# A change to a kernel

A Trainium2 kernel in Tile. Each change is traced through the code before it is run; then its result is given, and at the end why.

## The inputs

From the reference program:

~~~python
D_MODEL = 1024
BATCH = 1
SEQ = 512
DEPTH = 2
N_EVEN = (DEPTH + 1) // 2
N_ODD = DEPTH // 2
ATTN_HEADS = 4
QK_DIM = 64
V_DIM = 2 * QK_DIM
ATTN_WIDTH = ATTN_HEADS * V_DIM
Q_BLOCK = 128
LRU_WIDTH = D_MODEL // 2
LRU_HEADS = 4
LRU_HEAD_DIM = LRU_WIDTH // LRU_HEADS
CONV_WIDTH = 4
LRU_C = 8.0
LRU_MIN_RAD = 0.9
LRU_MAX_RAD = 0.999
Q_COLS = ATTN_HEADS * 2 * QK_DIM
K_COLS = ATTN_HEADS * 2 * QK_DIM
V_COLS = ATTN_WIDTH
IN_COLS = Q_COLS + K_COLS + V_COLS + 2 * LRU_WIDTH
MIX_WIDTH = ATTN_WIDTH + LRU_WIDTH
FOURIER_GROUPS = 4
FOURIER_GROUP_DIM = D_MODEL // FOURIER_GROUPS
D_FF = -(-8 * D_MODEL // (3 * 256)) * 256
EPS = 1e-6
kernel_name = 'hybrid_diffattn_rglru_fnet_encoder'
_drawn_inputs = setup_inputs
def setup_inputs(seed: int = 0) -> dict:
    key = jax.random.key(seed)
    ks = jax.random.split(key, 24)
    f32 = jnp.float32
    D = D_MODEL
    nrm = lambda k, shape, s: jax.random.normal(k, shape, f32) * s
    gain = lambda k, shape: 1.0 + 0.05 * jax.random.normal(k, shape, f32)
    rad2 = jax.random.uniform(ks[20], (N_EVEN, 2, LRU_WIDTH), f32,
                              LRU_MIN_RAD ** 2, LRU_MAX_RAD ** 2)
    a0 = jnp.sqrt(rad2)
    return {
        'x': jax.random.normal(ks[0], (BATCH, SEQ, D), f32),
        'ln_mix_pre': gain(ks[1], (DEPTH, D)),
        'ln_mix_post': gain(ks[2], (DEPTH, D)),
        'ln_ffn_pre': gain(ks[3], (DEPTH, D)),
        'ln_ffn_post': gain(ks[4], (DEPTH, D)),
        'w_in': nrm(ks[5], (N_EVEN, D, IN_COLS), D ** -0.5),
        'w_mix_out': nrm(ks[6], (N_EVEN, MIX_WIDTH, D), MIX_WIDTH ** -0.5),
        'lambda_q1': nrm(ks[7], (N_EVEN, QK_DIM), 0.1),
        'lambda_k1': nrm(ks[8], (N_EVEN, QK_DIM), 0.1),
        'lambda_q2': nrm(ks[9], (N_EVEN, QK_DIM), 0.1),
        'lambda_k2': nrm(ks[10], (N_EVEN, QK_DIM), 0.1),
        'attn_subln': gain(ks[11], (N_EVEN, V_DIM)),
        'conv_w': nrm(ks[12], (N_EVEN, CONV_WIDTH, LRU_WIDTH), CONV_WIDTH ** -0.5),
        'conv_b': nrm(ks[13], (N_EVEN, LRU_WIDTH), 0.01),
        'lru_w_a': nrm(ks[14], (N_EVEN, 2, LRU_HEADS, LRU_HEAD_DIM, LRU_HEAD_DIM), LRU_HEAD_DIM ** -0.5),
        'lru_b_a': nrm(ks[15], (N_EVEN, 2, LRU_WIDTH), 0.01),
        'lru_w_i': nrm(ks[16], (N_EVEN, 2, LRU_HEADS, LRU_HEAD_DIM, LRU_HEAD_DIM), LRU_HEAD_DIM ** -0.5),
        'lru_b_i': nrm(ks[17], (N_EVEN, 2, LRU_WIDTH), 0.01),
        'lru_lambda': jnp.log(a0) - jnp.log1p(-a0),
        'w_fourier_out': nrm(ks[18], (N_ODD, D, D), D ** -0.5),
        'w_ffn_gate': nrm(ks[19], (DEPTH, D, D_FF), D ** -0.5),
        'w_ffn_up': nrm(ks[21], (DEPTH, D, D_FF), D ** -0.5),
        'w_ffn_down': nrm(ks[22], (DEPTH, D_FF, D), D_FF ** -0.5),
    }
def setup_inputs(seed=0):
    import zlib
    import numpy as np
    out = dict(_drawn_inputs(seed))
    spreads = {}
    factors = {'lambda_q2': 5.371,
     'lambda_k2': 26.618,
     'lru_b_a': 51.938,
     'lru_b_i': 31.575,
     'lambda_q1': 64.0,
     'lambda_k1': 64.0}
    for name, (base, spread) in spreads.items():
        noise = np.random.default_rng([zlib.crc32(name.encode()), seed]).standard_normal(out[name].shape)
        drawn = base * np.exp(spread * noise) if base else spread * noise
        out[name] = __import__('jax').numpy.asarray(drawn.astype(out[name].dtype))
    for name, factor in factors.items():
        out[name] = (out[name] * factor).astype(out[name].dtype)
    return out
~~~

## The kernel

This version passes the check below.

~~~python
import math
from contextlib import ExitStack
import numpy as np
import concourse.bass as bass
import concourse.tile as tile
from concourse import mybir
from concourse._compat import with_exitstack
from concourse.masks import make_identity
F32 = mybir.dt.float32
F32R = mybir.dt.float32r
AF = mybir.ActivationFunctionType
ALU = mybir.AluOpType
AX = mybir.AxisListType
P = 128
D = 1024
S = 512
NT = S // P
KD = D // P
DFF = 2816
NF = DFF // P
HEADS = 4
QK = 64
EPS = 1e-6
LAM_INIT = 0.2
LRU_C = 8.0
NTILE = 33
NRAW = 3
@with_exitstack
def encoder_kernel(
    ctx: ExitStack,
    tc: tile.TileContext,
    x, ln_mix_pre, ln_mix_post, ln_ffn_pre, ln_ffn_post, w_in, w_mix_out,
    lambda_q1, lambda_k1, lambda_q2, lambda_k2, attn_subln, conv_w, conv_b,
    lru_w_a, lru_b_a, lru_w_i, lru_b_i, lru_lambda, w_fourier_out,
    w_ffn_gate, w_ffn_up, w_ffn_down, alibi, dft_pos, dft_ch,
    out,
):
    nc = tc.nc
    V, A, G, T = nc.vector, nc.scalar, nc.gpsimd, nc.tensor
    const = ctx.enter_context(tc.tile_pool(name="const", bufs=1))
    xpool = ctx.enter_context(tc.tile_pool(name="xpool", bufs=1))
    hpool = ctx.enter_context(tc.tile_pool(name="hpool", bufs=1))
    gpool = ctx.enter_context(tc.tile_pool(name="gpool", bufs=2))
    raws = ctx.enter_context(tc.tile_pool(name="raws", bufs=NRAW))
    tiles = ctx.enter_context(tc.tile_pool(name="tiles", bufs=NTILE))
    small = ctx.enter_context(tc.tile_pool(name="small", bufs=8))
    psum = ctx.enter_context(tc.tile_pool(name="psum", bufs=8, space=bass.MemoryType.PSUM))
    uid = [0]
    def nm(s):
        uid[0] += 1
        return f"{s}_{uid[0]}"
    def tile1k(name, dtype=F32):
        return tiles.tile([P, 1024], dtype, name=nm(name), tag="t")
    def pair(name, dtype=F32):
        t_ = tile1k(name, dtype)
        return t_[:, 0:S], t_[:, S:2 * S]
    def bank(name):
        return psum.tile([P, S], F32, name=nm(name), tag="ps")
    def sm(name, n=1):
        return small.tile([P, n], F32, name=nm(name), tag=f"sm{n}")
    def f(ap):
        return ap.bitcast(F32)
    def order_after(ins, others):
        for b in others:
            tc.add_manual_dep(
                ins.ins, b.ins.name,
                mybir.DependencyInfo(mybir.DependencyClass.NoSync, mybir.DependencyReason.DATA),
                reason="order",
            )
    sets = {"name": None, "prev": [], "cur": []}
    def act(out_, in_, func, name, **kw):
        ins = A.activation(out_, in_, func, **kw)
        if sets["name"] != name:
            sets.update(name=name, prev=sets["cur"], cur=[])
        order_after(ins, sets["prev"])
        sets["cur"].append(ins)
        return ins
    def split(hi, lo, src, lo_eng=V):
        A.copy(hi, src)
        lo_eng.tensor_tensor(out=lo, in0=src, in1=f(hi), op=ALU.subtract)
    def mm3(ps, l, r, start, stop):
        T.matmul(ps, lhsT=l[0], rhs=r[0], start=start, stop=False)
        T.matmul(ps, lhsT=l[0], rhs=r[1], start=False, stop=False)
        T.matmul(ps, lhsT=l[1], rhs=r[0], start=False, stop=stop)
    def gbc(ap, l, name, eng=G, after=None):
        g = gpool.tile([P, D], F32, name=nm(name), tag="g")
        d = eng.dma_start(g, ap[l:l + 1, :].broadcast_to([P, D]))
        if after is not None:
            order_after(d, [after])
        return g
    xt = [xpool.tile([P, D], F32, name=f"x{t}", tag=f"x{t}") for t in range(NT)]
    def load_x(t, n=1):
        for i in range(n):
            sl = slice(i * D // n, (i + 1) * D // n)
            nc.sync.dma_start(xt[t][:, sl], x[t * P:(t + 1) * P, sl])
    load_x(0, 2)
    g_pre0 = gbc(ln_mix_pre, 0, "gpre", nc.sync)
    units = []
    def unit_cols(ap, c0):
        return ("c", ap[:, c0:c0 + 256].rearrange("(kt p) f -> p kt f", p=P))
    def unit_rows(ap, r0):
        return ("r", ap[r0:r0 + 256, :].rearrange("(kt p) f -> p kt f", p=P))
    for u in (4, 5, 6, 7, "lru", 0, 2, 1, 3, 8, 9):
        if u == "lru":
            units.append(("l", None))
        else:
            units.append(unit_cols(w_in, u * 256))
    for u in (0, 2, 3, 1):
        units.append(unit_rows(w_mix_out, u * 256))
    def ffn_units(l):
        for u in range(NF // 2):
            units.append(unit_cols(w_ffn_gate[l], u * 256))
            units.append(unit_cols(w_ffn_up[l], u * 256))
        for u in range(NF // 2):
            units.append(unit_rows(w_ffn_down[l], u * 256))
    ffn_units(0)
    for u in range(4):
        units.append(unit_rows(w_fourier_out, u * 256))
    ffn_units(1)
    prepped = {}
    emitted = [0]
    consumed = [0]
    def prep_half():
        i = emitted[0]
        if i >= len(units):
            return
        kind, ap = units[i]
        halves = prepped.setdefault(i, [])
        h = len(halves)
        raw = raws.tile([P, 1024], F32, name=nm("raw"), tag="raw")
        if kind == "c":
            nc.sync.dma_start(raw.rearrange("p (k c) -> p k c", c=256), ap[:, 4 * h:4 * h + 4, :])
        elif kind == "r":
            nc.sync.dma_start(raw, ap[:, h, :])
        else:
            nc.sync.dma_start(raw.rearrange("p (dh j) -> p dh j", j=P),
                              (lru_w_a, lru_w_i)[h].rearrange("d h i j -> i (d h) j"))
        hi, lo = tile1k("whi", F32R), tile1k("wlo", F32R)
        split(hi, lo, raw)
        halves.append((hi, lo))
        if h:
            emitted[0] += 1
    def prep_one():
        prep_half()
        prep_half()
    def next_unit(ahead=3):
        i = consumed[0]
        consumed[0] += 1
        while emitted[0] <= i + ahead and emitted[0] < len(units):
            prep_one()
        return prepped.pop(i)
    def wcol(unit, kt, c0, n):
        hi, lo = unit[kt // 4]
        o = (kt % 4) * 256 + c0
        return hi[:, o:o + n], lo[:, o:o + n]
    ident = const.tile([P, P], F32, name="ident")
    make_identity(nc, ident)
    mhalf = const.tile([P, 4], F32, name="mhalf")
    V.memset(mhalf, -0.5)
    def inv_sqrt(m):
        r = sm("r")
        G.tensor_tensor(out=r, in0=m, in1=mhalf[:, 0:1], op=ALU.pow)
        return r
    def inv_rms(ssa, ssb, n):
        m0, m = sm("m"), sm("m")
        V.tensor_scalar(out=m0, in0=ssa, scalar1=n * EPS, scalar2=None, op0=ALU.add)
        V.tensor_scalar(out=m, in0=ssb, scalar1=m0, scalar2=1.0 / n, op0=ALU.add, op1=ALU.mult)
        return inv_sqrt(m)
    def pre_stats(t, junk):
        ss = [sm("ss"), sm("ss")]
        for h in range(2):
            A.activation(junk[h], xt[t][:, h * S:(h + 1) * S], AF.Square, accum_out=ss[h])
        return inv_rms(ss[0], ss[1], D)
    hn = {}
    def new_hn():
        hn["hi"] = hpool.tile([P, KD, S], F32R, name=nm("hnhi"), tag="hnhi")
        hn["lo"] = hpool.tile([P, KD, S], F32R, name=nm("hnlo"), tag="hnlo")
    def hns(kt, c0=0, n=S):
        return hn["hi"][:, kt, c0:c0 + n], hn["lo"][:, kt, c0:c0 + n]
    xn = {}
    def pre_norm(t, g):
        xs_ = pair("xn")
        r = pre_stats(t, xs_)
        for h in range(2):
            sl = slice(h * S, (h + 1) * S)
            V.scalar_tensor_tensor(out=xs_[h], in0=xt[t][:, sl], scalar=r, in1=g[:, sl], op0=ALU.mult, op1=ALU.mult)
        xn[t] = xs_
    def turn_x(t):
        for h, xh in enumerate(xn.pop(t)):
            pt = bank("pT")
            for k in range(4):
                T.transpose(pt[:, k * P:(k + 1) * P], xh[:, k * P:(k + 1) * P], ident)
            dst = slice(t * P, (t + 1) * P)
            pv = pt.rearrange("p (k c) -> p k c", c=P)
            split(hn["hi"][:, h * 4:h * 4 + 4, dst], hn["lo"][:, h * 4:h * 4 + 4, dst], pv)
    def post_norm(t, ps, g):
        ys = pair("y")
        ss = [sm("ss"), sm("ss")]
        for h in range(2):
            A.activation(ys[h], ps[h], AF.Square, accum_out=ss[h])
        r = inv_rms(ss[0], ss[1], D)
        for h in range(2):
            sl = slice(h * S, (h + 1) * S)
            y = ys[h]
            V.scalar_tensor_tensor(out=y, in0=ps[h], scalar=r, in1=g[:, sl], op0=ALU.mult, op1=ALU.mult)
            (G, V)[h].tensor_tensor(out=xt[t][:, sl], in0=xt[t][:, sl], in1=y, op=ALU.add)
    def proj_tok(ks, lhs, chunk, tail, finish, late=None, hook=None):
        ps = [[bank("pj"), bank("pj")] for _ in range(NT)]
        nk = len(ks)
        ws = {}
        ls = {}
        def w_of(i):
            if i not in ws:
                ws[i], ws[i + 1] = next_unit(3 if i + 2 < nk else 2)
            return ws[i]
        for i0 in range(0, nk - tail, chunk):
            for t in range(NT):
                for i in range(i0, i0 + chunk):
                    w = w_of(i)
                    if i not in ls:
                        ls[i] = lhs(ks[i])
                    for h in range(2):
                        mm3(ps[t][h], [a[:, t * P:(t + 1) * P] for a in ls[i]],
                            [b[:, h * S:(h + 1) * S] for b in w], i == 0, False)
                    if hook:
                        hook(i, t)
        for i in range(nk - tail, nk):
            w_of(i)
            ls[i] = lhs(ks[i])
        for t in range(NT):
            for h in range(2):
                for i in range(nk - tail, nk):
                    mm3(ps[t][h], [a[:, t * P:(t + 1) * P] for a in ls[i]],
                        [b[:, h * S:(h + 1) * S] for b in ws[i]], i == 0, i == nk - 1)
                if late and t >= 2 and h == 0:
                    late(t - 2)
            finish(t, ps[t])
        if late:
            deferred.extend((lambda: late(2), lambda: late(3)))
    deferred = []
    def col_tiles(unit_list, consume, halves):
        if halves:
            pss = [bank("pc") for _ in unit_list]
            for h in range(2):
                for (u, c), ps in zip(unit_list, pss):
                    for kt in range(KD):
                        mm3(ps[:, h * 256:(h + 1) * 256], wcol(u, kt, c, P), hns(kt, h * 256, 256), kt == 0, kt == KD - 1)
                    if deferred and (h == 1 or c == P):
                        deferred.pop(0)()
            for i, ps in enumerate(pss):
                consume(i, ps)
        else:
            for i, (u, c) in enumerate(unit_list):
                ps = bank("pc")
                for kt in range(KD):
                    mm3(ps, wcol(u, kt, c, P), hns(kt), kt == 0, kt == KD - 1)
                consume(i, ps)
    vs = []
    def make_v(t, between=None):
        ps = bank("pv")
        for j in range(2):
            if j and between:
                between()
            for kt in range(KD):
                mm3(ps[:, j * 256:(j + 1) * 256], hns(kt, t * P, P), wcol(uv[j], kt, 0, 256), kt == 0, kt == KD - 1)
        hl = pair("v", F32R)
        split(*hl, ps)
        vs.append(hl)
    new_hn()
    pre_norm(0, g_pre0)
    prep_half()
    turn_x(0)
    prep_half()
    load_x(1)
    pre_norm(1, g_pre0)
    prep_half()
    load_x(2)
    prep_half()
    load_x(3)
    uv = [next_unit(0), next_unit(0)]
    for t in range(2, NT):
        pre_norm(t, g_pre0)
    make_v(0, lambda: turn_x(1))
    turn_x(2)
    prep_one()
    make_v(1, lambda: turn_x(3))
    vecs = {}
    row0 = 0
    vrows = const.tile([P, P], F32, name="vrows")
    V.memset(vrows, 0.0)
    for name, ap in (
        ("cw", conv_w[0].rearrange("k (c p) -> (k c) p", p=P)),
        ("cb", conv_b[0].rearrange("(c p) -> c p", p=P)),
        ("ba", lru_b_a[0].rearrange("d (c p) -> (d c) p", p=P)),
        ("bi", lru_b_i[0].rearrange("d (c p) -> (d c) p", p=P)),
        ("lamv", lru_lambda[0].rearrange("d (c p) -> (d c) p", p=P)),
        ("subg", attn_subln[0].rearrange("(c p) -> c p", p=P)),
        ("g1", ln_mix_pre[1].rearrange("(c p) -> c p", p=P)),
    ):
        n = ap.shape[0]
        nc.sync.dma_start(vrows[row0:row0 + n, :], ap)
        vecs[name] = (row0, n)
        row0 += n
    lv = const.tile([P, 4, QK], F32, name="lv")
    for n, ap in enumerate((lambda_q1, lambda_k1, lambda_q2, lambda_k2)):
        nc.sync.dma_start(lv[:, n, :], ap[0:1, :].broadcast_to([P, QK]))
    uxr = [next_unit(1), next_unit(0)]
    xc, xcs = [None] * 4, [None] * 4
    vcols = const.tile([P, P], F32, name="vcols")
    cw, cb, ba, bi, lamv, subg, g1 = (vcols[:, r:r + n] for r, n in vecs.values())
    def turn_vecs():
        pvec = bank("pvec")
        T.transpose(pvec[:, 0:P], vrows, ident)
        V.tensor_copy(vcols, pvec[:, 0:P])
    xcp = [None] * 2
    def take_xr(c, ps):
        if c % 2 == 0:
            xcp[c // 2] = pair("xc")
        y = xcp[c // 2][c % 2]
        A.activation(y, ps, AF.Identity, bias=cb[:, c:c + 1], scale=cw[:, 8 + c:9 + c])
        for k, (o, i_) in ((0, (slice(2, S), slice(0, S - 2))), (1, (slice(1, S), slice(0, S - 1))), (3, (slice(0, S - 1), slice(1, S)))):
            V.scalar_tensor_tensor(out=y[:, o], in0=ps[:, i_], scalar=cw[:, k * 4 + c:k * 4 + c + 1], in1=y[:, o], op0=ALU.mult, op1=ALU.add)
        xc[c], xcs[c] = y, pair("xcs", F32R)
        split(*xcs[c], y)
    def make_xr(c):
        ps = bank("pxr")
        for kt in range(KD):
            mm3(ps, wcol(uxr[c // 2], kt, (c % 2) * P, P), hns(kt), kt == 0, kt == KD - 1)
        take_xr(c, ps)
    turn_vecs()
    make_xr(0)
    prep_one()
    make_xr(1)
    prep_one()
    lam2 = const.tile([P, 2], F32, name="lam2")
    lj = const.tile([P, QK], F32, name="lj")
    for m in range(2):
        V.tensor_tensor(out=lj, in0=lv[:, 2 * m, :], in1=lv[:, 2 * m + 1, :], op=ALU.mult)
        V.reduce_sum(out=lam2[:, m:m + 1], in_=lj, axis=AX.X)
    elam = const.tile([P, 2], F32, name="elam")
    act(elam, lam2, AF.Exp, "exp")
    nlam = const.tile([P, 1], F32, name="nlam")
    V.scalar_tensor_tensor(out=nlam, in0=elam[:, 0:1], scalar=LAM_INIT, in1=elam[:, 1:2], op0=ALU.add, op1=ALU.subtract)
    V.tensor_scalar(out=nlam, in0=nlam, scalar1=-1.0, scalar2=None, op0=ALU.mult)
    subg2 = const.tile([P, 1], F32, name="subg2")
    V.tensor_scalar(out=subg2, in0=subg, scalar1=1.0 - LAM_INIT, scalar2=None, op0=ALU.mult)
    n8 = [const.tile([P, 8], F32, name=f"n8_{i}") for i in range(6)]
    V.tensor_scalar(out=n8[0], in0=lamv, scalar1=-1.0, scalar2=None, op0=ALU.mult)
    V.tensor_tensor(out=n8[1], in0=lamv, in1=n8[0], op=ALU.max)
    act(n8[2], n8[1], AF.Exp, "exp", scale=-1.0)
    V.tensor_scalar(out=n8[3], in0=n8[2], scalar1=2.0, scalar2=None, op0=ALU.add)
    V.reciprocal(n8[3], n8[3])
    V.tensor_tensor(out=n8[3], in0=n8[2], in1=n8[3], op=ALU.mult)
    V.tensor_tensor(out=n8[4], in0=n8[3], in1=n8[3], op=ALU.mult)
    V.memset(n8[5], 2.0 / 19.0)
    for k in (17, 15, 13, 11, 9, 7, 5, 3, 1):
        V.tensor_tensor(out=n8[5], in0=n8[5], in1=n8[4], op=ALU.mult)
        V.tensor_scalar(out=n8[5], in0=n8[5], scalar1=2.0 / k, scalar2=None, op0=ALU.add)
    V.tensor_tensor(out=n8[5], in0=n8[5], in1=n8[3], op=ALU.mult)
    V.tensor_scalar(out=n8[0], in0=n8[0], scalar1=0.0, scalar2=None, op0=ALU.max)
    V.tensor_tensor(out=n8[5], in0=n8[5], in1=n8[0], op=ALU.add)
    cl = const.tile([P, 8], F32, name="cl")
    clh = const.tile([P, 8], F32, name="clh")
    V.tensor_scalar(out=cl, in0=n8[5], scalar1=-LRU_C, scalar2=None, op0=ALU.mult)
    V.tensor_scalar(out=clh, in0=cl, scalar1=0.5, scalar2=None, op0=ALU.mult)
    ulru = next_unit(0)
    gates = {}
    last_ix = [None]
    def make_gates(c):
        for d in range(2):
            g2 = pair("gate")
            for n, b_ in enumerate((ba, bi)):
                ps = bank("pg")
                o = (d * 4 + c) * P
                mm3(ps, [w[:, o:o + P] for w in ulru[n]], xcs[c], True, True)
                act(g2[n], ps, AF.Sigmoid, "sigmoid", bias=b_[:, d * 4 + c:d * 4 + c + 1])
            last_ix[0] = G.tensor_tensor(out=g2[1], in0=g2[1], in1=xc[c], op=ALU.mult)
            gates[d, c] = g2
    lru_ac = {}
    thp = {}
    def lru_decay(d, c):
        r, ix = gates[d, c]
        if d == 0:
            thp[c] = pair("th")
        j = d * 4 + c
        th = thp[c][d]
        act(th, r, AF.Tanh, "exp", scale=clh[:, j:j + 1])
        act(r, r, AF.Exp, "exp", scale=cl[:, j:j + 1])
        V.scalar_tensor_tensor(out=th, in0=r, scalar=1.0, in1=th, op0=ALU.add, op1=ALU.mult)
        V.tensor_scalar(out=r, in0=th, scalar1=1.0, scalar2=None, op0=ALU.add)
        V.scalar_tensor_tensor(out=th, in0=th, scalar=2.0, in1=th, op0=ALU.add, op1=ALU.mult)
        lru_ac[d, c] = (r, th, ix)
    hsum = [None] * 4
    def lru_root(d, c):
        a_, q, ix = lru_ac[d, c]
        act(q, q, AF.Sqrt, "sqrt", scale=-1.0)
        G.tensor_tensor(out=ix, in0=ix, in1=q, op=ALU.mult)
    def lru_scan(d, c):
        a_, q, u = lru_ac.pop((d, c))
        if d == 0:
            V.tensor_tensor_scan(out=u, data0=a_, data1=u, initial=0.0, op0=ALU.mult, op1=ALU.add)
            hsum[c] = u
        else:
            V.tensor_tensor_scan(out=u[:, ::-1], data0=a_[:, ::-1], data1=u[:, ::-1], initial=0.0, op0=ALU.mult, op1=ALU.add)
            G.tensor_tensor(out=hsum[c], in0=hsum[c], in1=u, op=ALU.add)
    qks = {}
    bias = {}
    def proj_qk(h0):
        qh = {}
        for z in range(2):
            u = next_unit(1)
            for h in (h0, h0 + 1):
                if z == 0:
                    bias[h] = tile1k("bias")
                    G.dma_start(bias[h][:, 0:896], alibi[h])
                ps = bank("pqk")
                for kt in range(KD):
                    mm3(ps, wcol(u, kt, (h - h0) * P, P), hns(kt), kt == 0, kt == KD - 1)
                    if kt == KD // 2 - 1:
                        yield
                qh[z, h] = pair("qk", F32R)
                split(*qh[z, h], ps)
                if z == 1:
                    qks[h] = (qh[0, h], qh[1, h])
                yield
    probs = {}
    sums = {}
    def scores(h, t):
        q_, k_ = qks[h]
        pr = pair("p")
        if t == 0:
            sums[h] = sm("sums", 8)
        s_ = sums[h]
        for m in range(2):
            sl = slice(m * QK, (m + 1) * QK)
            ps = bank("psc")
            mm3(ps, [a[sl, t * P:(t + 1) * P] for a in q_], [a[sl, :] for a in k_], True, True)
            mx = sm("mx")
            V.tensor_tensor_reduce(out=pr[m], in0=ps, in1=bias[h][:, 384 - t * P:384 - t * P + S],
                                   op0=ALU.add, op1=ALU.max, scale=1.0 / math.sqrt(QK), scalar=-3.0e38, accum_out=mx)
            V.tensor_scalar(out=mx, in0=mx, scalar1=-1.0, scalar2=None, op0=ALU.mult)
            act(pr[m], pr[m], AF.Exp, "exp", bias=mx, accum_out=s_[:, m * NT + t:m * NT + t + 1])
        c1 = sm("c1")
        V.reciprocal(c1, s_[:, NT + t:NT + t + 1])
        V.scalar_tensor_tensor(out=c1, in0=c1, scalar=nlam, in1=s_[:, t:t + 1], op0=ALU.mult, op1=ALU.mult)
        V.scalar_tensor_tensor(out=pr[0], in0=pr[1], scalar=c1, in1=pr[0], op0=ALU.mult, op1=ALU.add)
        probs[h, t] = pr[0]
    aT = {}
    def turn(h, t):
        a_ = probs.pop((h, t))
        if t % 2 == 0:
            aT[h] = [tile1k("aT", F32R).rearrange("p (k q) -> p k q", q=2 * P) for _ in range(2)]
        pT = bank("paT")
        for kt in range(4):
            T.transpose(pT[:, kt * P:(kt + 1) * P], a_[:, kt * P:(kt + 1) * P], ident)
        split(*[a[:, :, (t % 2) * P:(t % 2 + 1) * P] for a in aT[h]], pT.rearrange("p (k q) -> p k q", q=P))
    poT, oT, pos_, on = {}, {}, {}, {}
    def av(h, j):
        if j == 0:
            poT[h] = bank("poT")
        for kt in range(4):
            mm3(poT[h][:, j * 256:(j + 1) * 256], [b[:, h * P:(h + 1) * P] for b in vs[kt]], [a[:, kt, :] for a in aT[h]], kt == 0, kt == 3)
        if j == 1:
            oT[h] = pair("oT")
            A.copy(oT[h][0], poT[h])
    def norm_o(h):
        po = bank("po")
        for t in range(NT):
            T.transpose(po[:, t * P:(t + 1) * P], oT[h][0][:, t * P:(t + 1) * P], ident)
        o = oT[h][1]
        A.activation(o, po, AF.Square)
        m = sm("m4", 4)
        V.reduce_sum(out=m, in_=o.rearrange("p (t d) -> p t d", d=P), axis=AX.X)
        s2 = sm("s2", 4)
        V.scalar_tensor_tensor(out=s2, in0=sums[h][:, 0:NT], scalar=P * EPS, in1=sums[h][:, 0:NT], op0=ALU.mult, op1=ALU.mult)
        V.tensor_tensor(out=m, in0=m, in1=s2, op=ALU.add)
        V.tensor_scalar(out=m, in0=m, scalar1=1.0 / P, scalar2=None, op0=ALU.mult)
        r = sm("r4", 4)
        G.tensor_tensor(out=r, in0=m, in1=mhalf, op=ALU.pow)
        for t in range(NT):
            A.activation(o[:, t * P:(t + 1) * P], po[:, t * P:(t + 1) * P], AF.Copy, scale=r[:, t:t + 1])
        on[h] = o
    mixT = [None] * 8
    def turn_o(h):
        pT = bank("pmT")
        for t in range(NT):
            T.transpose(pT[:, t * P:(t + 1) * P], on[h][:, t * P:(t + 1) * P], ident)
        hi, lo = mixT[h] = pair("mx", F32R)
        A.activation(hi, pT, AF.Copy, scale=subg2)
        V.scalar_tensor_tensor(out=lo, in0=pT, scalar=subg2, in1=f(hi), op0=ALU.mult, op1=ALU.subtract)
    yg = [None] * 4
    ygp = [None] * 2
    def proj_yg():
        for c in range(4):
            if c % 2 == 0:
                u = next_unit(1)
                ygp[c // 2] = pair("yg")
            ps = bank("pyg")
            for kt in range(KD):
                mm3(ps, wcol(u, kt, (c % 2) * P, P), hns(kt), kt == 0, kt == KD - 1)
                if kt == KD // 2 - 1:
                    yield
            if c < 3:
                A.copy(ygp[c // 2][c % 2], ps)
                ps = ygp[c // 2][c % 2]
            yg[c] = ps
            yield
    def take_yg(c):
        y = ygp[c // 2][c % 2]
        act(y, yg[c], AF.Gelu_apprx_tanh, "gelu")
        V.tensor_tensor(out=y, in0=y, in1=hsum[c], op=ALU.mult)
        mixT[4 + c] = pair("mx", F32R)
        split(*mixT[4 + c], y)
    fill = proj_qk(0)
    make_xr(2)
    make_gates(0)
    make_xr(3)
    make_gates(1)
    make_v(2)
    prep_one()
    make_gates(2)
    make_gates(3)
    lru = [(d, c) for c in range(4) for d in range(2)]
    for dc in lru:
        lru_decay(*dc)
    make_v(3)
    for _ in fill:
        pass
    for dc in lru:
        lru_root(*dc)
    steps = [(h, t) for h in range(HEADS) for t in range(NT)]
    n = len(steps)
    def finish_step(i):
        if 0 <= i - 2 < n and steps[i - 2][1] % 2:
            av(steps[i - 2][0], steps[i - 2][1] // 2)
        if 0 <= i - 1 < n:
            turn(*steps[i - 1])
        if 0 <= i - 3 < n and steps[i - 3][1] == NT - 1:
            norm_o(steps[i - 3][0])
        if 0 <= i - 5 < n and steps[i - 5][1] == NT - 1:
            turn_o(steps[i - 5][0])
    for i in range(n):
        scores(*steps[i])
        if i % 8 == 0:
            fill = proj_qk(2) if i == 0 else proj_yg()
        next(fill)
        if 2 * i < len(lru):
            lru_scan(*lru[2 * i])
            lru_scan(*lru[2 * i + 1])
        finish_step(i)
    for c in range(4):
        take_yg(c)
    drain = iter(range(n, n + 5))
    def drain_hook(i, t):
        if True:
            for j in drain:
                finish_step(j)
                break
    def ffn(l, after, tail, hook=None):
        gated = [None] * NF
        def consume(i, ps, u):
            fc = 2 * u + (i % 2)
            if i < 2:
                if i == 0:
                    gated[fc], gated[fc + 1] = pair("gated")
                act(gated[fc], ps, AF.Silu, "silu")
            else:
                V.tensor_tensor(out=gated[fc], in0=gated[fc], in1=ps, op=ALU.mult)
        for u in range(NF // 2):
            ug = next_unit(3 if u else 1)
            uu = next_unit(3 if u else 0)
            col_tiles([(ug, 0), (ug, P), (uu, 0), (uu, P)], lambda i, ps, u=u: consume(i, ps, u), u == 0)
        g = gbc(ln_ffn_post, l, "gpost")
        def lhs(k):
            hl = pair("gs", F32R)
            split(*hl, gated[k])
            return hl
        def finish(t, ps):
            post_norm(t, ps, g)
            after(t)
        proj_tok(range(NF), lhs, 2, tail, finish, hook=hook)
    g_post0 = gbc(ln_mix_post, 0, "gpost", after=last_ix[0])
    g_fpre0 = gbc(ln_ffn_pre, 0, "gpre", after=last_ix[0])
    new_hn()
    def fin0(t, ps):
        post_norm(t, ps, g_post0)
        pre_norm(t, g_fpre0)
    proj_tok((0, 1, 4, 5, 6, 7, 2, 3), lambda k: mixT[k], 2, 6, fin0, turn_x, drain_hook)
    xs = [None] * NT
    def pre_norm_tok(t):
        r = pre_stats(t, pair("junk"))
        hi = hn["hi"][:, 2 * t:2 * t + 2, :].rearrange("p a b -> p (a b)")
        lo = hn["lo"][:, 2 * t:2 * t + 2, :].rearrange("p a b -> p (a b)")
        A.activation(hi, xt[t], AF.Copy, scale=r)
        V.scalar_tensor_tensor(out=lo, in0=xt[t], scalar=r, in1=f(hi), op0=ALU.mult, op1=ALU.subtract)
        xs[t] = (hi, lo)
    first = [True]
    def after0(t):
        if first[0]:
            first[0] = False
            new_hn()
        pre_norm_tok(t)
    posT = []
    def load_dft(i, t):
        if i in (8, 10) and t == 0:
            for k in (i - 8, i - 7):
                hi, lo = pair("pos", F32R)
                G.dma_start(hi, dft_pos[0, k * P:(k + 1) * P, :])
                G.dma_start(lo, dft_pos[1, k * P:(k + 1) * P, :])
                posT.append((hi, lo))
    ffn(0, after0, 6, load_dft)
    chT = []
    for n in range(2):
        w = tile1k("ch", F32R)
        G.dma_start(w, dft_ch[n])
        chT.append(w)
    def ch(kt, z, c):
        o = (kt * 2 + z) * 256 + c * P
        return [w[:, o:o + P] for w in chT]
    uts, ups = [None] * 8, {}
    def pos_dft(c, ks):
        if c not in ups:
            ups[c] = bank("put")
        for k in ks:
            mm3(ups[c], [a[:, c * P:(c + 1) * P] for a in xs[k]], posT[k], k == 0, k == 3)
        if ks[-1] == 3:
            hi, lo = pair("u", F32R)
            A.activation(hi, ups[c], AF.Copy, scale=g1[:, c:c + 1])
            V.scalar_tensor_tensor(out=lo, in0=ups[c], scalar=g1[:, c:c + 1], in1=f(hi), op0=ALU.mult, op1=ALU.subtract)
            uts[c] = (hi, lo)
    for c in range(6):
        pos_dft(c, (0, 1, 2))
    for c in range(6):
        pos_dft(c, (3,))
    for c in (6, 7):
        pos_dft(c, (0, 1, 2, 3))
    fT = [None] * 8
    for grp in range(4):
        ut = uts[2 * grp:2 * grp + 2]
        for i in range(2):
            pe, po = bank("pe"), bank("po")
            for kt in range(2):
                mm3(pe[:, 0:258], ch(kt, 0, i), [a[:, 0:258] for a in ut[kt]], kt == 0, kt == 1)
            for kt in range(2):
                mm3(po[:, 0:256], ch(kt, 1, i), [a[:, 256:512] for a in ut[kt]], kt == 0, kt == 1)
            e, y = pair("e")
            A.copy(e[:, 0:258], pe[:, 0:258])
            V.tensor_copy(y[:, 0:257:256], e[:, 0:257:256])
            V.tensor_tensor(out=y[:, 1:256], in0=e[:, 1:256], in1=po[:, 1:256], op=ALU.subtract)
            V.tensor_tensor(out=y[:, 511:256:-1], in0=e[:, 1:256], in1=po[:, 1:256], op=ALU.add)
            fT[2 * grp + i] = pair("f", F32R)
            split(*fT[2 * grp + i], y)
    g_post1 = gbc(ln_mix_post, 1, "gpost")
    g_fpre1 = gbc(ln_ffn_pre, 1, "gpre")
    new_hn()
    def fin1(t, ps):
        post_norm(t, ps, g_post1)
        pre_norm(t, g_fpre1)
    proj_tok(range(8), lambda k: fT[k], 2, 6, fin1, turn_x)
    def after1(t):
        for h in range(2):
            nc.sync.dma_start(out[t * P:(t + 1) * P, h * S:(h + 1) * S], xt[t][:, h * S:(h + 1) * S])
    ffn(1, after1, 4)
_INS = ['x', 'ln_mix_pre', 'ln_mix_post', 'ln_ffn_pre', 'ln_ffn_post', 'w_in', 'w_mix_out',
        'lambda_q1', 'lambda_k1', 'lambda_q2', 'lambda_k2', 'attn_subln', 'conv_w', 'conv_b',
        'lru_w_a', 'lru_b_a', 'lru_w_i', 'lru_b_i', 'lru_lambda', 'w_fourier_out',
        'w_ffn_gate', 'w_ffn_up', 'w_ffn_down']
_SQUEEZE = {'x', 'w_in', 'w_mix_out', 'lru_w_a', 'lru_w_i', 'w_fourier_out'}
def _parts(a):
    def r12(v):
        m, e = np.frexp(v)
        return np.ldexp(np.rint(m * 4096.0) / 4096.0, e)
    hi = r12(a)
    lo = r12(a - hi)
    return np.stack([hi, lo]).astype(np.float32)
def _constants():
    p = np.arange(P)[:, None]
    u = np.arange(896)[None, :]
    slopes = 2.0 ** (-8.0 * np.arange(1, HEADS + 1) / HEADS)
    alibi = (-math.sqrt(QK) * slopes[:, None, None] * np.abs(p - (u - 384))).astype(np.float32)
    s = np.arange(S)
    ang = 2.0 * np.pi * ((s[:, None] * s[None, :]) % S) / S
    pos = np.empty((S, S))
    pos[:, :256] = np.cos(ang[:, :256])
    pos[:, 256] = np.cos(ang[:, 256])
    pos[:, 257:] = np.sin(ang[:, 1:256])
    pos /= math.sqrt(S)
    c = np.arange(256)
    angc = 2.0 * np.pi * ((c[:, None] * c[None, :]) % 256) / 256
    chm = np.stack([np.cos(angc), np.sin(angc)]) / 16.0
    chm = chm.reshape(2, 2, P, 256).transpose(2, 1, 0, 3).reshape(P, 1024)
    return {'alibi': alibi, 'dft_pos': _parts(pos), 'dft_ch': _parts(chm)}
def kernel(**inputs):
    import concourse.bacc as _bacc
    import concourse.tile as _tile
    from concourse.bass_utils import run_bass_kernel_spmd as _run
    nc = _bacc.Bacc("TRN2", target_bir_lowering=False, num_devices=1)
    arrays, args = {}, []
    given = {}
    for name in _INS:
        a = np.ascontiguousarray(inputs[name])
        if name in _SQUEEZE:
            a = a.reshape(a.shape[1:])
        given[name] = a
    given.update(_constants())
    for name, a in given.items():
        arrays[f"in_{name}_dram"] = a
        args.append(nc.dram_tensor(f"in_{name}_dram", a.shape, mybir.dt.from_np(a.dtype), kind="ExternalInput").ap())
    args.append(nc.dram_tensor("out_0_dram", (S, D), F32, kind="ExternalOutput").ap())
    with _tile.TileContext(nc) as tc:
        encoder_kernel(tc, *args)
    r = _run(nc, [arrays], core_ids=[0])
    return r.results[0]["out_0_dram"].reshape(1, S, D)
~~~

## The check

Each version is built for the chip and then run in the instruction-level simulator with its race detector on. The run must end, and the outputs must be finite and agree with the reference within bounds. A version can fail by a data race, a semaphore race, a deadlock, NaN or inf, wrong values, a read of memory that it has not written, or a refusal by the build. The simulator fills memory that was never written with NaN and refuses most reads of bytes that still belong to an earlier tile. Tile gives a tile its slot at its first write; tiles of one tag take their slots in the order in which the code first writes them, while other ready work may be reordered; a deadlock over slots is found when the kernel is built. The race detector takes semaphore waits and drains, with what follows from them, as order. Queue order serves between TensorE's matmuls and transposes, except in the row-tile case below; on another engine it does not order a compute instruction's write after an earlier compute instruction's read, whatever the distance. It also counts as data races, when nothing orders them, two engines on one PSUM bank and 32-partition quadrant, reads included; two matmuls from different row tiles of one tiling mode into one bank and quadrant; and two Pool instructions in which different Q7 cores both read or both write the same 16 partitions, the cores being counted from each operand's start partition. A wait on an engine's compute instruction covers its earlier compute instructions. Most reads of SBUF or PSUM bytes last written under another tensor's name are refused, padding included.

## Change 1, to the kernel above

~~~diff
--- before.py
+++ after.py
@@ -204,37 +204,40 @@
             y = ys[h]
             V.scalar_tensor_tensor(out=y, in0=ps[h], scalar=r, in1=g[:, sl], op0=ALU.mult, op1=ALU.mult)
             (G, V)[h].tensor_tensor(out=xt[t][:, sl], in0=xt[t][:, sl], in1=y, op=ALU.add)
-    def proj_tok(ks, lhs, chunk, tail, finish, late=None, hook=None):
+    def proj_tok(ks, lhs, chunk, tail, finish, late=None, hook=None, spare=False):
         ps = [[bank("pj"), bank("pj")] for _ in range(NT)]
         nk = len(ks)
         ws = {}
         ls = {}
-        def w_of(i):
+        def part(t, h, i):
             if i not in ws:
                 ws[i], ws[i + 1] = next_unit(3 if i + 2 < nk else 2)
-            return ws[i]
-        for i0 in range(0, nk - tail, chunk):
-            for t in range(NT):
-                for i in range(i0, i0 + chunk):
-                    w = w_of(i)
-                    if i not in ls:
-                        ls[i] = lhs(ks[i])
-                    for h in range(2):
-                        mm3(ps[t][h], [a[:, t * P:(t + 1) * P] for a in ls[i]],
-                            [b[:, h * S:(h + 1) * S] for b in w], i == 0, False)
-                    if hook:
-                        hook(i, t)
-        for i in range(nk - tail, nk):
-            w_of(i)
-            ls[i] = lhs(ks[i])
+            if i not in ls:
+                ls[i] = lhs(ks[i])
+            mm3(ps[t][h], [a[:, t * P:(t + 1) * P] for a in ls[i]],
+                [b[:, h * S:(h + 1) * S] for b in ws[i]], i == 0, i == nk - 1)
+        def chunks(ts):
+            for i0 in range(0, nk - tail, chunk):
+                for t in ts:
+                    for i in range(i0, i0 + chunk):
+                        for h in range(2):
+                            part(t, h, i)
+                        if hook:
+                            hook()
+        chunks(range(NT - spare))
         for t in range(NT):
-            for h in range(2):
-                for i in range(nk - tail, nk):
-                    mm3(ps[t][h], [a[:, t * P:(t + 1) * P] for a in ls[i]],
-                        [b[:, h * S:(h + 1) * S] for b in ws[i]], i == 0, i == nk - 1)
-                if late and t >= 2 and h == 0:
+            seq = [(h, i) for h in range(2) for i in range(nk - tail, nk)]
+            if spare and t == 0:
+                seq.sort(key=lambda hi: hi[1] == nk - 1)
+            for n, (h, i) in enumerate(seq):
+                part(t, h, i)
+                if hook:
+                    hook()
+                if late and t >= 2 and n == tail - 1:
                     late(t - 2)
             finish(t, ps[t])
+            if spare and t == 0:
+                chunks([NT - 1])
         if late:
             deferred.extend((lambda: late(2), lambda: late(3)))
     deferred = []
@@ -548,14 +551,15 @@
             lru_scan(*lru[2 * i])
             lru_scan(*lru[2 * i + 1])
         finish_step(i)
-    for c in range(4):
-        take_yg(c)
-    drain = iter(range(n, n + 5))
-    def drain_hook(i, t):
-        if True:
-            for j in drain:
-                finish_step(j)
-                break
+    count = [0]
+    def drain():
+        stage = {1: n, 3: n + 1, 5: n + 2, 15: n + 4}.get(count[0])
+        if stage:
+            finish_step(stage)
+        if count[0] in (2, 4):
+            for c in ((0, 1), (2, 3))[count[0] // 4]:
+                take_yg(c)
+        count[0] += 1
     def ffn(l, after, tail, hook=None):
         gated = [None] * NF
         def consume(i, ps, u):
@@ -585,7 +589,7 @@
     def fin0(t, ps):
         post_norm(t, ps, g_post0)
         pre_norm(t, g_fpre0)
-    proj_tok((0, 1, 4, 5, 6, 7, 2, 3), lambda k: mixT[k], 2, 6, fin0, turn_x, drain_hook)
+    proj_tok((0, 1, 4, 5, 6, 7, 2, 3), lambda k: mixT[k], 2, 6, fin0, turn_x, drain, True)
     xs = [None] * NT
     def pre_norm_tok(t):
         r = pre_stats(t, pair("junk"))
@@ -601,13 +605,15 @@
             new_hn()
         pre_norm_tok(t)
     posT = []
-    def load_dft(i, t):
-        if i in (8, 10) and t == 0:
-            for k in (i - 8, i - 7):
-                hi, lo = pair("pos", F32R)
-                G.dma_start(hi, dft_pos[0, k * P:(k + 1) * P, :])
-                G.dma_start(lo, dft_pos[1, k * P:(k + 1) * P, :])
-                posT.append((hi, lo))
+    calls = [0]
+    def load_dft():
+        calls[0] += 1
+        k = len(posT)
+        if k < 4 and calls[0] >= 32 + 4 * k:
+            hi, lo = pair("pos", F32R)
+            G.dma_start(hi, dft_pos[0, k * P:(k + 1) * P, :])
+            G.dma_start(lo, dft_pos[1, k * P:(k + 1) * P, :])
+            posT.append((hi, lo))
     ffn(0, after0, 6, load_dft)
     chT = []
     for n in range(2):
~~~

### Trace

1. The hunks in order.
- `proj_tok` gains `spare`. `w_of` becomes `part(t, h, i)`, which fetches weights and `lhs` on demand. The chunk loop becomes `chunks(ts)`, the hook takes no arguments and is also called in the tail, and with `spare` t=3 starts late. Touches PSUM tag `ps` (8 banks) and SBUF tag `t` (33 slots).
- The four `take_yg` calls and the five drain steps move into `drain()`, driven by `count`. Touches `mixT`, `hsum`, `ygp`, the bank in `yg[3]`, `poT[3]` and `oT[3]`.
- The first `proj_tok` call passes `drain, True`.
- `load_dft` counts calls and loads one `pos` tile at a time.

2. Call counts for the first projection: nk=8, tail=6, chunk=2, and `range(NT - spare)` is `range(3)`. `chunks` runs i0=0 only, so t=0,1,2 times i=0,1 gives six hook calls, counts 0 to 5. The tail of t=0 has 12 parts, counts 6 to 17. `chunks([NT - 1])` then adds counts 18 and 19. All keys 1, 3, 5, 15, 2 and 4 are reached once.

3. Is a drain step lost, since `n + 3` is absent? With n=16, `finish_step(19)` looks at steps 17, 18, 16 and 14. The first three are out of range and steps[14] is (3,2), whose t is not 3, so it did nothing. The others: 16 gives `turn(3,3)` and `turn_o(2)`; 17 gives `av(3,1)`; 18 gives `norm_o(3)`; 20 gives `turn_o(3)`. Order and content are kept.

4. Does `drain` see the right `n`? The loop variable in `for n, (h, i) in enumerate(seq)` is local to `proj_tok`. The outer `n` is rebound only at `for n in range(2)` for `chT`, after this projection. It is 16 throughout.

5. Is every `mixT[k]` set before `lhs` reads it? `ks` is (0,1,4,5,6,7,2,3). i=0 and 1 use heads 0 and 1, turned at loop steps 8 and 12. Count 2 gives `(0,1)[...]` through `2 // 4 == 0`, so channels 0 and 1; count 4 gives channels 2 and 3. These fill `mixT[4..7]` before i=2 in the tail. `mixT[2]` comes at count 1, before i=6.
`mixT[3]` is the close one. The stable sort orders t=0 as h0 i2..6, h1 i2..6, then (0,7), (1,7). The tenth part has count 15, and its hook runs `turn_o(3)` immediately before part (0,7) calls `lhs(3)`. No `None` is unpacked.

6. Are weights matched? First uses of i run 0,1,2,…,7, so `next_unit` is called at 0, 2, 4, 6 with both halves stored. Units come as rows of u=0,2,3,1, matching mix pieces 0/1, 4/5, 6/7, 2/3. Each bank still sees `i == 0` first and `i == nk - 1` last; the sort only moves i=7 to the end. Every `pj` tile owns its bank, so the start flag, which the Trainium skill (PSUM) says clears bits over the whole bank and written quadrants, clears no other open group.

7. PSUM slots. First-write order is pj00, pj01, paT, pmT(2), pj10, pj11, pj20, pj21, po, pmT(3), pj30, pj31, pT… On entry `poT[3]` and `yg[3]` are also held. At pmT(2) that is two held, two pj, paT and pmT: six.
Can pj20 and pj21 starve? Four earlier pj and the two held banks leave two free once paT and pmT(2) are split. Further, `av(3,1)` plus its copy releases `poT[3]`, and Gelu releases `yg[3]`, neither needing pj20. Then six pj plus po plus pmT(3) makes eight. Evacuating po and pmT(3) frees two for pj30 and pj31. No cycle; this is what holding back t=3 provides.

8. Tag `t`, where a deadlock could arise. The last `proj_yg` unit emitted through unit 11. i=0 emits units 12 to 14, so 16 weight tiles live. `hsum`, `vs`, `aT`, `probs` and `oT[2]` have last readers that need no later `t` tile: the multiply by `hsum`, the `av` matmuls, and transposes into PSUM. Held firmly are 16 weights, `mixT[0..1]` and two `ygp`: 20.
Then `mixT[2]`, `mixT[4..5]`, `oT[3]`, `mixT[6..7]` are written, and `ygp` goes. i=2 emits unit 15 and i=4 emits unit 16; i=6 with lookahead 2 emits none. Now 16 + 7 + 8 = 31, with `oT[3]` at 32 until its transposes, which need only banks. `mixT[3]` then makes 32 with `oT[3]` gone, y(0) makes 33, and y(0) is released by the adds into `xt`. xn(0) makes 33 of 33.

9. Does y(1) then find a slot? xn(0) waits for `late(0)` in t=2. `chunks([NT - 1])`, written before t=1's tail, finishes the last reads of unit 11 and `mixT[0..1]`, so six tiles return. It needs only banks pj30 and pj31, free by step 7. In fact those reads do not depend on xn(0) either. The rest of the tail holds 12 weights, six mix tiles, eight FFN weight tiles, and a few y/xn: under 33. Closed.

10. Activation order: Gelu is ordered after the Exp group by `order_after`. No drain step calls `act`, so no Exp activation follows a Gelu in code; Silu comes later. `G` still receives no PSUM operand.

11. `new_hn()` precedes the hooks, but drain steps do not read `hn`, and `proj_yg` has yielded eight times in i=8..15, so its reads of the old tile are traced before `turn_x` writes the new one.

12. `load_dft`: each FFN chunk makes eight calls. Thresholds 32, 36, 40, 44 give loads at the end of chunk 6, twice in chunk 8, and in chunk 10. The 64 chunk calls suffice; tail calls stop at `k < 4`. Indices 0..3 are in order, and both halves of each pair are written by `G.dma_start` before `pos_dft`.
Slots: 16 weights, 7 gated, 2 gs and pos0 make 26; at chunk 10, 16 + 5 + 2 + 4 = 27. In the tail, 20 weights, four gs, one gated and four pos make 29, and two further gs make 31 before that gated tile leaves. Then y or junk on 30 makes 31 or 32. Within 33.

13. The other callers: `NT - False` is 4, and the tail's on-demand fetch follows the same i order in h=0 of t=0. `n == tail - 1` is the end of h=0, where `late` ran before. FFN 1 has no hook, so `if hook` skips.

14. Weighing: no fault closes on any schedule. The riskiest new access is slot 33 for xn(0) with unit 11 still needed by t=3. `chunks([NT - 1])` after `finish(t, ps[t])`, with two free banks, closes it. The next is `lhs(3)`, closed by stage 15 falling one part earlier. The forecast is a pass, with residual doubt over the exact slot accounting.

Verdict before the run: it passes the check (chance of passing: 88 in 100).

### Result

The version passed the check.

## Why change 1 passed

A near version deadlocked:

~~~text
DeadlockException: Deadlock detected!
Tile gpost_640_3925 (needed by I-3926, InstDMACopy from kernel.py::87) is waiting for a slot of tag 'g' of pool 'gpool' (bufs=2); all of that tag's slots are held by gpost_335_1889, gpre_336_1891.
Tile po_373_2030 (needed by I-2031, InstMatmult from kernel.py::472) is waiting for a slot of tag 'ps' of pool 'psum' (bufs=8); all of that tag's slots are held by pj_339_1895, pj_340_1896, pj_341_1897, pj_342_1898, pj_343_1899, pj_344_1900, pj_345_1901, pj_346_1902.
[cut]
~~~

From that version to this one:

~~~diff
--- before.py
+++ after.py
@@ -205,38 +205,38 @@
             V.scalar_tensor_tensor(out=y, in0=ps[h], scalar=r, in1=g[:, sl], op0=ALU.mult, op1=ALU.mult)
             (G, V)[h].tensor_tensor(out=xt[t][:, sl], in0=xt[t][:, sl], in1=y, op=ALU.add)
-    def proj_tok(ks, lhs, chunk, tail, finish, late=None, hook=None):
+    def proj_tok(ks, lhs, chunk, tail, finish, late=None, hook=None, spare=False):
         ps = [[bank("pj"), bank("pj")] for _ in range(NT)]
         nk = len(ks)
         ws = {}
         ls = {}
-        def w_of(i):
+        def part(t, h, i):
             if i not in ws:
                 ws[i], ws[i + 1] = next_unit(3 if i + 2 < nk else 2)
-            return ws[i]
-        for i0 in range(0, nk - tail, chunk):
-            for t in range(NT):
-                for i in range(i0, i0 + chunk):
-                    w = w_of(i)
-                    if i not in ls:
-                        ls[i] = lhs(ks[i])
-                    for h in range(2):
-                        mm3(ps[t][h], [a[:, t * P:(t + 1) * P] for a in ls[i]],
-                            [b[:, h * S:(h + 1) * S] for b in w], i == 0, False)
-                    if hook:
-                        hook()
-        for i in range(nk - tail, nk):
-            w_of(i)
+            if i not in ls:
+                ls[i] = lhs(ks[i])
+            mm3(ps[t][h], [a[:, t * P:(t + 1) * P] for a in ls[i]],
+                [b[:, h * S:(h + 1) * S] for b in ws[i]], i == 0, i == nk - 1)
+        def chunks(ts):
+            for i0 in range(0, nk - tail, chunk):
+                for t in ts:
+                    for i in range(i0, i0 + chunk):
+                        for h in range(2):
+                            part(t, h, i)
+                        if hook:
+                            hook()
+        chunks(range(NT - spare))
         for t in range(NT):
-            for h in range(2):
-                for i in range(nk - tail, nk):
-                    if i not in ls:
-                        ls[i] = lhs(ks[i])
-                    mm3(ps[t][h], [a[:, t * P:(t + 1) * P] for a in ls[i]],
-                        [b[:, h * S:(h + 1) * S] for b in ws[i]], i == 0, i == nk - 1)
-                    if hook:
-                        hook()
-                if late and t >= 2 and h == 0:
+            seq = [(h, i) for h in range(2) for i in range(nk - tail, nk)]
+            if spare and t == 0:
+                seq.sort(key=lambda hi: hi[1] == nk - 1)
+            for n, (h, i) in enumerate(seq):
+                part(t, h, i)
+                if hook:
+                    hook()
+                if late and t >= 2 and n == tail - 1:
                     late(t - 2)
             finish(t, ps[t])
+            if spare and t == 0:
+                chunks([NT - 1])
         if late:
             deferred.extend((lambda: late(2), lambda: late(3)))
@@ -554,9 +554,9 @@
     count = [0]
     def drain():
-        stage = {1: n, 4: n + 1, 6: n + 2, 11: n + 4}.get(count[0])
+        stage = {1: n, 3: n + 1, 5: n + 2, 15: n + 4}.get(count[0])
         if stage:
             finish_step(stage)
-        if count[0] in (2, 5):
-            for c in ((0, 1), (2, 3))[count[0] // 5]:
+        if count[0] in (2, 4):
+            for c in ((0, 1), (2, 3))[count[0] // 4]:
                 take_yg(c)
         count[0] += 1
@@ -590,5 +590,5 @@
         post_norm(t, ps, g_post0)
         pre_norm(t, g_fpre0)
-    proj_tok((0, 1, 4, 5, 6, 7, 2, 3), lambda k: mixT[k], 2, 6, fin0, turn_x, drain)
+    proj_tok((0, 1, 4, 5, 6, 7, 2, 3), lambda k: mixT[k], 2, 6, fin0, turn_x, drain, True)
     xs = [None] * NT
     def pre_norm_tok(t):
~~~

The easiest break was PSUM tag `ps`, with eight slots. The eight `pj` accumulators stay held until `finish`, which needs the matmuls on `mixT[3]`. `turn_o(3)` makes that piece out of `norm_o(3)`, whose `po` needs a bank of its own.

In the near version `finish_step(n + 2)`, which calls `norm_o(3)`, ran at count 6. Each `t` makes two hook calls, so count 6 follows the first matmuls of t=3, and all eight `pj` tiles were already written. The message shows exactly this: `po_373_2030` waits while `pj_339_1895` to `pj_346_1902` hold every slot. The `gpost_640_3925` wait follows: `gpost_335_1889` and `gpre_336_1891` are likely the gains of `fin0`, which cannot finish.

Here `chunks(range(NT - spare))` writes only six `pj` banks, and stage 5 asks for `po` at the last of those six hook calls. Six plus `po` plus `pmT` is eight. The sort keeps i=7 of t=0 last, so `turn_o(3)` at count 15 comes just before `lhs(3)`. `chunks([NT - 1])` writes t=3 only after `finish(0)`.

The deciding rule, first writes of one tag in code order with a slot taken at the first write, comes from the check's text; that the `pj` tiles still held every slot comes from the message.

On a chip. No chip run of this version is shown, and a pass in the simulator leaves that open.

The trace in hindsight. Step 7 decided it: it listed the first writes of tag `ps`, counted "six `pj` plus po plus pmT(3) makes eight", and credited the held-back t=3. The near version's message confirms that cause. Step 14 nevertheless ranked "slot 33 for xn(0)" as the riskiest access; the near run broke on PSUM slots instead, which is a ranking and not a false count. Recounted and right: hook counts 0 to 5, 6 to 17, 18 and 19; stage 15 at the tenth tail part; 33 of 33 slots at xn(0); 64 chunk calls in `load_dft`.



The pass settles the doubt in step 14 about "exact slot accounting": the build found no cycle over tag `t` or tag `ps`. No step rested on left-out lines.

To carry over. When work that needs fresh PSUM banks is moved inside a projection whose accumulators can fill all eight, list the first writes of that tag in code order and check that enough accumulators are still unwritten at each moved bank request their completion depends on.
